# A change to a kernel

A Trainium2 kernel in raw Bass. Each change is traced through the code before it is run; then its result is given, and at the end why.

## The inputs

From the reference program:

~~~python
D_MODEL = 1024
BATCH = 1
SEQ = 256
DEPTH = 2
N_EVEN = (DEPTH + 1) // 2
N_ODD = DEPTH // 2
EPS = 1e-6
GLA_HEADS = 4
GLA_DK = 64
GLA_DV = 128
GLA_RANK = 16
GLA_TAU = 16.0
GLA_CHUNK = 64
GLA_QK = GLA_HEADS * GLA_DK
GLA_V = GLA_HEADS * GLA_DV
SWA_HEADS = 8
SWA_KV_HEADS = 2
SWA_HEAD_DIM = 64
SWA_GROUP = SWA_HEADS // SWA_KV_HEADS
WINDOW = 128
SWA_BLOCK = 128
SWA_Q = SWA_HEADS * SWA_HEAD_DIM
SWA_KV = SWA_KV_HEADS * SWA_HEAD_DIM
N_BUCKETS = 32
MAX_DISTANCE = 128
IN_SPLITS = (GLA_QK, GLA_QK, GLA_V, GLA_V, GLA_RANK, SWA_Q, SWA_KV, SWA_KV)
IN_COLS = GLA_QK + GLA_QK + GLA_V + GLA_V + GLA_RANK + SWA_Q + SWA_KV + SWA_KV
MIX_OUT = GLA_V + SWA_Q
POOL_WINDOWS = (2, 4, 8, 16)
POOL_GROUP = D_MODEL // 4
D_FF = 4 * D_MODEL
DEPTH_2 = 1
PLE_DIM = 256
MOBA_HEADS = 8
MOBA_HEAD_DIM = D_MODEL // 16
MOBA_WIDTH = MOBA_HEADS * MOBA_HEAD_DIM
MOBA_BLOCK = 256
MOBA_TOPK = 3
MOBA_Q_CHUNK = 64
RET_HEADS = 4
RET_HEAD_DIM = D_MODEL // 8
RET_CHUNK = 256
def setup_inputs(seed=0):
    out = dict(first_inputs(seed))
    for name, value in second_inputs(seed + 1).items():
        if name != "x":
            out[name + "_2"] = value
    return out
def setup_inputs(seed=0):
    import zlib
    import numpy as np
    out = dict(_drawn_inputs(seed))
    spreads = {}
    factors = {'gla_b_gate': 6.075,
     'gla_norm_w': 5.666,
     'attn_sinks': 8.0,
     'attn_norm_2': 3.161,
     'ret_norm_2': 7.448,
     'ffn_norm_2': 11.904,
     'conv_b_2': 31.371,
     'ple_norm_2': 200.0,
     'final_norm_2': 23.822,
     'p_2': 8.0,
     'w_ple_2': 8.0,
     'w_ple_gate_2': 8.0}
    for name, (base, spread) in spreads.items():
        noise = np.random.default_rng([zlib.crc32(name.encode()), seed]).standard_normal(out[name].shape)
        drawn = base * np.exp(spread * noise) if base else spread * noise
        out[name] = __import__('jax').numpy.asarray(drawn.astype(out[name].dtype))
    for name, factor in factors.items():
        out[name] = (out[name] * factor).astype(out[name].dtype)
    return out
~~~

## The kernel

This version passes the check below. Parts that the changes do not touch are left out, as marked.

~~~python
from contextlib import ExitStack
import concourse.bass as bass
from concourse import mybir
P = 128
F32 = mybir.dt.float32
F32R = mybir.dt.float32r
I32 = mybir.dt.int32
ALU = mybir.AluOpType
ACT = mybir.ActivationFunctionType
AX_X = mybir.AxisListType.X
S = 256
D = 1024
DT = D // P
COLS = 256
KT = 8
# ... lines 16 to 32 left out
N_IN2, N_OUT2, N_FFN, N_FDOWN, N_PLE, N_PLEG = 78, 92, 96, 118, 130, 131
N_ALL = 135
FDOWN_KT = (8, 8, 6)
U_POOL, U_UP, U_IN2, U_OUT2, U_FFN, U_PLE, U_PLEG = 29, (13, 33), 49, 63, 67, 89, 93
C_ID, C_ANTI, C_HOT, C_MASK, C_DIST, C_DECAY, C_CNT = 0, 128, 256, 384, 512, 768, 1792
C_ALL = C_CNT + 4 * POOL_PAD
V_NORM, V_ADAB, V_FINAL, V_ATTN2, V_FFN2, V_PLE2, V_FINAL2 = 0, 32, 128, 136, 144, 152, 160
V_RET, V_PSCALE, V_CONVB, V_GLAW, V_BGATE, V_CONVW, V_C = 168, 172, 180, 202, 203, 205, 271
V_ALL = 279
# ... lines 42 to 44 left out
def spread(ap, n):
    return bass.AP(ap.tensor, ap.offset, [list(ap.ap[0]), [0, n], *[list(x) for x in ap.ap[1:]]])
# ... lines 47 to 53 left out
def build(nc, x, c, norm_w, ada_w, ada_b, attn_w_in, gla_w_gate, gla_b_gate, gla_norm_w, attn_sinks,
# ... lines 55 to 73 left out
    GLR_COL = 1536
    ctx = ExitStack()
    with ctx:
        def sb(name, shape, dt=F32, scope=ctx):
            return scope.enter_context(nc.sbuf_tensor(name, shape, dt))
        def sem(name):
            return ctx.enter_context(nc.semaphore(name))
# ... lines 81 to 88 stand in the diff
        HN = [sb(f"HN{s}", [P, 2, S]) for s in range(2)]
        sq_sum = sb("sq_sum", [P, 2, S])
        sq = sb("sq", [P, 2, S])
        ln_ms = sb("ln_ms", [P, S])
        rstd = sb("rstd", [P, S])
        ones = sb("ones", [P, P])
        eps6 = sb("eps6", [P, 1])
# ... lines 96 to 98 left out
        V = sb("V", [P, V_ALL])
# ... lines 100 to 137 left out
        with ExitStack() as gated:
            f_hi = sb("f_hi", [P, F2T, S], F32R, gated)
            f_lo = sb("f_lo", [P, F2T, S], F32R, gated)
            UP = sb("UP", [P, 2, 2 + S], F32, gated)
# ... lines 142 to 144 left out
            SG = sb("SG", [P, 2, S], F32, gated)
# ... lines 146 to 176 left out
        G = [ctx.enter_context(nc.psum_tensor(f"G{n}", [P, 512], F32)) for n in range(4)]
        A = [ctx.enter_context(nc.psum_tensor(f"A{n}", [P, 512], F32)) for n in range(4)]
        def halves(bank):
            return bank[:, :].rearrange("p (t s) -> p t s", t=2)
        def sems(*names):
            return [sem(n) for n in names]
        consts_in, vecs_in, x_in, small_in, glr_in, table_out, table_in, decay_in, p_in, out_done = sems(
            "consts_in", "vecs_in", "x_in", "small_in", "glr_in", "table_out", "table_in", "decay_in",
            "p_in", "out_done")
        raw_full = sems(*(f"raw_full{n}" for n in range(RAW)))
        ada_full = sems(*(f"ada_full{n}" for n in range(3)))
        early_full = sems(*(f"early_full{n}" for n in range(6)))
        hi_done, lo_done, block_used, ada_used = sems("hi_done", "lo_done", "block_used", "ada_used")
        g_free = sems(*(f"g_free{n}" for n in range(4)))
        a_full = sems(*(f"a_full{n}" for n in range(4)))
        a_free = sems(*(f"a_free{n}" for n in range(4)))
        down_half, down_free0, down_free1 = sems("down_half", "down_free0", "down_free1")
        dve_step, act_step, pe_step = sems("dve_step", "act_step", "pe_step")
        norm_ready, hhi_ready, h_ready, ssq_ready, rstd_ready, ms5_scaled = sems(
            "norm_ready", "hhi_ready", "h_ready", "ssq_ready", "rstd_ready", "ms5_scaled")
        acc_clear, mod_ready, setup_ready, c_sigmoid = sems("acc_clear", "mod_ready", "setup_ready", "c_sigmoid")
        g_split, g_ready, max_ready, prob_ready, prob_scaled, mix_ready = sems(
            "g_split", "g_ready", "max_ready", "prob_ready", "prob_scaled", "mix_ready")
        z_ready, decay_ready, exp_ready, gla_ready, osq_ready, ors_ready = sems(
# ... lines 201 to 208 stand in the diff
        def take(name, bank):
            USE[name] = (bank, uses[bank])
            uses[bank] += 1
        def take_attention(r, v):
            if v < ATT_UNITS:
                take(f"scores{r}{v}", v % 2)
            if 1 <= v <= ATT_UNITS:
# ... lines 216 to 246 left out
        def bank_empty(pe, name):
# ... lines 248 to 250 left out
            return A[bank]
        def bank_done(name, ins):
            ins.then_inc(a_full[USE[name][0]], 1)
        def bank_full(eng, name):
            bank, before = USE[name]
            eng.wait_ge(a_full[bank], before + 1)
            return A[bank]
        def bank_read(name, ins):
            ins.then_inc(a_free[USE[name][0]], 1)
# ... lines 260 to 267 stand in the diff
        @block.sync
        def _(sp):
            def load(n, src, i=0):
                if n >= RAW:
                    sp.wait_ge(lo_done, n - RAW + 1 + i * 4)
                sp.dma_start(raw[n % RAW][:, 0:k_tiles(n), :], src).then_inc(raw_full[n % RAW], 16)
            with nc.allow_non_contiguous_dma(reason="weight blocks"):
                sp.dma_start(C[:, 0:C_DECAY], shape_consts[:, 0:C_DECAY]).then_inc(consts_in, 16)
                sp.dma_start(C[:, C_DECAY:], shape_consts[:, C_CNT:C_ALL]).then_inc(consts_in, 16)
                rows = [(norm_w.rearrange("l s (t p) -> (l s t) p", p=P), 32, 0, 0),
                        (ada_b.rearrange("l s (t p) -> (l s t) p", p=P), 96, 0, 32)]
                at = 0
# ... lines 280 to 287 left out
                for r, count, slot, at in rows:
                    sp.dma_start(vrows[at:at + count, slot, :], r).then_inc(vecs_in, 16)
                sp.dma_start(x_rows, x[0].rearrange("(k p) d -> p k d", p=P)).then_inc(x_in, 16)
                sp.dma_start(rb[:, :], rel_bias).then_inc(small_in, 16)
                sp.dma_start(w_gla[:, :], gla_w_gate[0]).then_inc(small_in, 16)
                sp.dma_start(sinks[:, :], bass.AP(attn_sinks.tensor, attn_sinks.offset, [[0, P], [1, HEADS]])
                             ).then_inc(small_in, 16)
                sp.dma_start(g_raw[:, :, :], w_in[:, :, GLR_COL:GLR_COL + 16]).then_inc(glr_in, 16)
                bank_was_read(sp, "table")
                sp.dma_start(scratch.ap(), t8[:, :]).then_inc(table_out, 16)
                sp.wait_ge(table_out, 16)
                sp.dma_start(hankel[:, :, :],
                             bass.AP(scratch, 0, [[1, P], [HANKEL, HEADS], [1, S]])).then_inc(table_in, 16)
                for j, col in enumerate(ATTN_COLS):
                    if 1 <= j < RAW:
                        sp.wait_ge(ada_used, (14, 16, 17)[j - 1])
# ... lines 304 to 316 left out
                for j in range(14):
                    load(N_IN2 + j, w_in2[:, :, j * COLS:(j + 1) * COLS])
                    if j == 4:
                        sp.wait_ge(h_ready, 4 * SPLIT["n5"] + 1)
                        sp.dma_start(DECAY, shape_consts[:, C_DECAY:C_CNT].rearrange(
                            "p (h s) -> p h s", h=4)).then_inc(decay_in, 16)
                for j in range(4):
                    load(N_OUT2 + j, w_out2[:, :, j * COLS:(j + 1) * COLS])
                with sp.Fori(0, 5) as i:
                    for j in range(4):
                        w = w_up2 if j % 2 == 0 else w_gate2
                        load(N_FFN + j, w[:, :, bass.ds(i * 2 * COLS + (j // 2) * COLS, COLS)], i)
# ... lines 329 to 335 stand in the diff
                        load(N_FDOWN + 3 * g + j,
                             w_down2[:, j * KT:j * KT + FDOWN_KT[j], g * COLS:(g + 1) * COLS])
                sp.wait_ge(lo_done, N_PLE - RAW + 1)
                sp.dma_start(raw[N_PLE % RAW][:, :, :].rearrange("p (k g) n -> p k (g n)", k=2), w_ple
                             ).then_inc(raw_full[N_PLE % RAW], 16)
                for j in range(4):
                    load(N_PLEG + j, w_pleg[:, :, j * COLS:(j + 1) * COLS])
                for k in range(2):
                    sp.wait_ge(rows_dve, k + 1)
                    sp.wait_ge(rows_act, k + 1)
                    sp.dma_start(out[0, k * P:(k + 1) * P, :], orow[:, k, :]).then_inc(out_done, 16)
                sp.wait_ge(out_done, 32)
        @block.gpsimd
        def _(pool):
            def load(m, slot, k, part):
                pool.dma_start(ada_raw[slot][:, :], ada[m][:, k, part * D:(part + 1) * D]).then_inc(
                    ada_full[slot], 16)
            for t in range(3 * DT):
                part, k = first_block(t)
                if t == 3:
                    pool.wait_ge(vecs_in, 16 * 14)
                if 3 <= t < 9:
                    pool.dma_start(early[t - 3], ada[0][:, k, part * D:(part + 1) * D]).then_inc(
# ... lines 359 to 363 left out
            def load_at(m, part, i):
                pool.dma_start(ada_raw[part][:, :],
                               ada[m][:, bass.ds(i, 1), part * D:(part + 1) * D].rearrange(
                                   "p a n -> p (a n)")).then_inc(ada_full[part], 16)
            for m in (1, 2):
                for part in range(3):
                    pool.wait_ge(ada_used, 3 * DT * m + part - 2)
# ... lines 371 to 375 left out
                with pool.Fori(1, DT) as i:
                    for part in range(3):
                        pool.wait_ge(ada_used, i * 3 + (3 * DT * m + part - 2))
                        load_at(m, part, i)
            with pool.Fori(0, DT) as i:
                for part in range(2):
                    pool.wait_ge(ada_used, i * 2 + (9 * DT + part - 1))
# ... lines 383 to 387 left out
        def _(pe):
# ... lines 389 to 393 left out
            def block_ready(n, i=0):
                pe.wait_ge(lo_done, n + 1 + i * 4)
            def g_empty(u, i=0):
                if u >= 4:
                    pe.wait_ge(g_free[u % 4], u // 4 + i)
            def feature_tile(n, dst, cols, kts, hi, lo, start=True, stop=True, split=None):
                for a, (kb, ka) in enumerate(kts):
                    if split and a % 2 == 0:
                        pe.wait_ge(h_ready, 4 * SPLIT[split] + a // 2 + 1)
                    last = product(dst, w_hi[n % 2][:, kb, cols], w_lo[n % 2][:, kb, cols],
                                   hi[:, ka, :], lo[:, ka, :], start and a == 0, stop and a == len(kts) - 1)
                return last
            def feature_block(n, u, split=None, i=0, order=range(KT)):
                block_ready(n, i)
                g_empty(u, i)
# ... lines 409 to 414 stand in the diff
                    toks = slice(k * P, k * P + P)
                    pe.matmul(dst, h_hi[:, t, toks], w_hi[n % 2][:, t, cols], start=t == 0, stop=False)
                    pe.matmul(dst, h_hi[:, t, toks], w_lo[n % 2][:, t, cols], start=False, stop=False)
                    last = pe.matmul(dst, h_lo[:, t, toks], w_hi[n % 2][:, t, cols], start=False,
                                     stop=t == KT - 1)
                return last
            def token_block(n, u):
                block_ready(n)
                g_empty(u)
                for k in range(2):
                    last = token_tile(n, halves(G[u % 4])[:, k, :], k, slice(0, COLS))
                last.then_inc(block_used, 1)
            def mean_square(norm, squares=sq_sum):
                pe.wait_ge(ssq_ready, SQUARES[norm])
                dst = bank_empty(pe, f"ms{norm}")
                for m in range(2):
                    last = pe.matmul(dst[:, 0:S], ones[:, :], squares[:, m, :], start=m == 0, stop=m == 1)
                bank_done(f"ms{norm}", last)
# ... lines 433 to 445 left out
            def attention(r, v):
# ... lines 447 to 458 left out
                if 1 <= v <= ATT_UNITS:
# ... lines 460 to 462 left out
                    for e in range(2):
                        for k in range(w % 2 + 1):
                            at = (2 * e + k) * P
# ... lines 466 to 504 left out
            last = feature_tile(0, G[0][:, 0:S], slice(0, P), [(k, k) for k in range(KT)], h_hi, h_lo,
                                split="n0")
# ... lines 507 to 549 left out
            for m in range(2):
                for k in range(2):
                    at = (2 * m + k) * P
# ... lines 553 to 585 left out
            for m in range(2):
                dst = bank_empty(pe, f"go{m}")
                for e in range(2):
                    h = 2 * m + e
                    for k in range(2):
                        at = e * S + k * P
                        last = pe.matmul(dst[:, at:at + P], GV[:, k, h * P:h * P + P], AM[:, k, h, :],
                                         start=True, stop=False, skip_group_check=True)
                        for ch in range(max(2 * k, 1), 2 * k + 2):
                            at = e * S + ch * 64
# ... lines 596 to 607 left out
            def up(layer):
                with pe.Fori(0, 4) as i:
                    for j in range(4):
                        feature_block(N_UP[layer] + j, U_UP[layer] + j, i=i,
                                      split=("n1", "n3")[layer] if j == 0 else None)
            def down(layer):
                with pe.Fori(0, 4) as i:
                    for j in range(4):
# ... lines 616 to 618 left out
                        for m in range(2):
                            if j == 0:
                                pe.wait_ge((down_free0, down_free1)[m], i + (5 * layer + 1))
# ... lines 622 to 626 left out
                        last.then_inc(block_used, 1)
# ... lines 628 to 637 left out
            for g in range(4):
                g_empty(U_POOL + g)
                for m in range(2):
                    if m == 0:
                        pe.wait_ge(h_ready, 4 * SPLIT["pool"] + g + 1)
                    last = feature_tile(N_POOL, halves(G[(U_POOL + g) % 4])[:, m, :], slice(m * P, m * P + P),
                                        [(2 * g, 2 * g), (2 * g + 1, 2 * g + 1)], h_hi, h_lo)
            last.then_inc(block_used, 1)
# ... lines 646 to 666 left out
            for j in range(3, 14):
# ... lines 668 to 671 left out
                for v, blocks in ((0, (0, 2)), (2, (4,)), (4, (1, 3)), (6, (5,))):
                    if j - 3 == v:
                        for u in (U_IN2 + n for n in blocks):
                            pe.wait_ge(g_free[u % 4], u // 4 + 1)
                if j < 13:
                    attention(1, j - 3)
                if j == 12:
                    for u in range(U_IN2 + 8, U_IN2 + 12):
                        pe.wait_ge(g_free[u % 4], u // 4 + 1)
# ... lines 681 to 693 left out
            for name, src in (("rm", GG), ("rv", OSQ)):
                for m in range(2):
                    if name == "rm":
                        bank_was_read(pe, f"ro{m}")
                    else:
                        pe.wait_ge(osq_ready, 2 + m + 1)
                    dst = bank_empty(pe, f"{name}{m}")
                    bank_done(f"{name}{m}", pe.matmul(halves(dst), ones[:, :], src[:, 2 * m:2 * m + 2, :],
# ... lines 702 to 713 stand in the diff
                    block_ready(n)
                    pe.wait_ge(f_ready, (4, 8, 11)[j])
                    for m in range(2):
                        if j == 0:
                            pe.wait_ge((down_free0, down_free1)[m], 11 + g)
                        last = feature_tile(n, A[m][:, 0:S], slice(m * P, m * P + P),
                                            [(k, KT * j + k) for k in range(FDOWN_KT[j])], f_hi, f_lo,
# ... lines 721 to 723 left out
                    last.then_inc(block_used, 1)
# ... lines 725 to 729 left out
                            last = pe.transpose(dst[:, t * S + k * P:t * S + k * P + P],
                                                p_rows[:, k, t * P:t * P + P], ident)
                    bank_done("pt", last)
            pe.wait_ge(p_ready, 1)
            block_ready(N_PLE)
            for g in range(4):
                g_empty(U_PLE + g)
# ... lines 737 to 743 stand in the diff
                pe.wait_ge(fin_ready, q + 1)
                dst = bank_empty(pe, f"out{q}")
                for k in range(2):
                    for t in range(2):
                        at = (2 * k + t) * P
                        last = pe.transpose(dst[:, at:at + P], X[:, 2 * q + t, k * P:k * P + P], ident)
                bank_done(f"out{q}", last)
            for j in range(4):
                feature_block(N_PLEG + j, U_PLEG + j, split="n7" if j == 0 else None)
# ... lines 753 to 766 left out
        def _(dve):
            chain = Chain(dve, dve_step)
            ada_at = [0]
            def split_lo(n, i=0):
                k = k_tiles(n)
                dve.wait_ge(hi_done, n + 1 + i * 4)
                dve.tensor_tensor(w_lo[n % 2][:, 0:k, :], raw[n % RAW][:, 0:k, :],
                                  w_hi[n % 2][:, 0:k, :].bitcast(F32), ALU.subtract).then_inc(lo_done, 1)
            def ada_block(m, k, part, i=0):
                dve.wait_ge(ada_full[part], 16 * (DT * m + k - 1) + i * 32)
                if m < 3:
                    dve.wait_ge(ada_used, 3 * (DT * m + k) + part - 2 + i * 6)
                elif part < 2:
                    dve.wait_ge(ada_used, 9 * DT + 2 * k + part - 1 + i * 4)
# ... lines 781 to 790 left out
            def ada_first(t):
                part, k = first_block(t)
# ... lines 793 to 803 left out
                else:
                    dve.scalar_tensor_tensor(out=ada_acc[:, part, :], in0=src,
                                             scalar=c_silu[:, k:k + 1], in1=ada_acc[:, part, :],
                                             op0=ALU.mult, op1=ALU.add).then_inc(ada_used, 1)
# ... lines 808 to 835 left out
            def residual_pair(n, u, t, gate, squares=True):
                dve.wait_ge(block_used, n + 1)
                src = halves(G[u % 4])
                if gate is None:
                    ins = dve.tensor_tensor(X[:, t:t + 2, :], src, X[:, t:t + 2, :], ALU.add)
                else:
                    for m in range(2):
                        ins = dve.scalar_tensor_tensor(out=X[:, t + m, :], in0=src[:, m, :],
                                                       scalar=gate[:, t + m:t + m + 1], in1=X[:, t + m, :],
                                                       op0=ALU.mult, op1=ALU.add)
                ins.then_inc(g_free[u % 4], 1)
                if squares:
                    dve.wait_ge(g_free[u % 4], u // 4 + 1)
                    add_squares(t, t == 0)
            def clear_sums():
                dve.memset(sq_sum[:, 0, :], 0.0).then_inc(down_free0, 1)
                dve.memset(sq_sum[:, 1, :], 0.0).then_inc(down_free1, 1)
            def residual_tile(phase, n, g, m, gate, i=0):
                if m == 0:
                    dve.wait_ge(down_half, 4 * phase + g + 1 + i)
                else:
# ... lines 857 to 870 stand in the diff
                                             scalar=final_sq[:, bass.ds(at, 1)], in1=HN[1][:, m, :],
                                             op0=ALU.mult, op1=ALU.add)
                dve.tensor_tensor(sq_sum[:, m, :], sq_sum[:, m, :], sq[:, m, :], ALU.add
                                  ).then_inc(ssq_ready, 1)
            def low_pair(split, p, src, position=None, shift=None):
                position = p if position is None else position
                dve.wait_ge(hhi_ready, 4 * SPLIT[split] + position + 1)
                hi = h_hi[:, 2 * p:2 * p + 2, :].bitcast(F32)
# ... lines 879 to 885 left out
                ins.then_inc(h_ready, 1)
            def norm(split, k, gain, shift=None, roots=rstd):
                dve.wait_ge(rstd_ready, k + 1)
                for p in range(5):
                    if p < 4:
                        if p >= 2:
                            dve.wait_ge(h_ready, 4 * SPLIT[split] + p - 1)
                        for m in range(2):
                            t = 2 * p + m
                            ins = dve.scalar_tensor_tensor(out=HN[p % 2][:, m, :], in0=X[:, t, :],
                                                           scalar=gain[:, t:t + 1], in1=roots[:, :],
                                                           op0=ALU.mult, op1=ALU.mult)
                        ins.then_inc(norm_ready, 1)
                    if p >= 1:
                        dve.wait_ge(norm_ready, 4 * NORMED[split] + p)
                        low_pair(split, p - 1, HN[(p - 1) % 2][:, :, :], shift=shift)
            def norm_in_place(k, gain):
                dve.wait_ge(rstd_ready, k + 1)
# ... lines 904 to 1077 left out
            def mlp(layer):
# ... lines 1079 to 1082 left out
                with dve.Fori(0, 4) as i:
                    done = 0
                    for j in range(4):
# ... lines 1086 to 1092 left out
                        at = bass.ds(i * 8 + 2 * j, 2)
# ... lines 1094 to 1127 left out
            for g in range(5):
                if g < 4:
# ... lines 1130 to 1138 left out
                    if g >= 2:
                        dve.wait_ge(h_ready, 4 * SPLIT["pool"] + g - 1)
# ... lines 1141 to 1146 left out
                    dve.tensor_tensor(hn[:, :, 0:POOL_PAD], head, H[:, tiles, POOL_PAD:2 * POOL_PAD],
                                      ALU.subtract).then_inc(norm_ready, 1)
                if g >= 1:
                    dve.wait_ge(norm_ready, 4 * NORMED["pool"] + g)
# ... lines 1151 to 1160 left out
            dve.wait_ge(rstd_ready, 5)
            bank_read("ms5", dve.tensor_tensor(ln_ms5[:, :], src[:, 0:S], rstd[:, :], ALU.mult))
            bank_was_read(dve, "ms5")
            dve.tensor_tensor(ln_ms5[:, :], ln_ms5[:, :], rstd[:, :], ALU.mult).then_inc(ms5_scaled, 1)
# ... lines 1165 to 1184 left out
            for m in range(2):
                u = U_IN2 + 12 + m
                dve.wait_ge(g_free[u % 4], u // 4 + 1)
# ... lines 1188 to 1196 left out
            for m in range(2):
                dve.wait_ge(ors_ready, 2 + m + 1)
                mix = MIX[:, 4 + 2 * m:6 + 2 * m, :]
                for e in range(2):
                    h = 2 * m + e
                    ins = dve.scalar_tensor_tensor(out=MIX[:, 4 + h, :], in0=GG[:, h, :],
                                                   scalar=V[:, V_RET + h:V_RET + h + 1], in1=RO[:, h, :],
                                                   op0=ALU.mult, op1=ALU.mult)
                chain(ins)
                dve.tensor_tensor(mix, mix, RG[:, 2 * m:2 * m + 2, :], ALU.mult).then_inc(mix_ready, 1)
# ... lines 1207 to 1226 stand in the diff
                chain(ins)
                for tap in (1, 0):
                    for m in range(2):
                        ins = dve.scalar_tensor_tensor(out=CV[:, m, :], in0=UP[:, m, tap:tap + S],
                                                       scalar=vec(V_CONVW + tap * F2T, m), in1=CV[:, m, :],
                                                       op0=ALU.mult, op1=ALU.add)
                    if tap:
                        chain(ins)
                ins.then_inc(conv_ready, 1)
            def gated_gate(j, i=0):
                u, p = U_FFN + j, j // 2
                dve.wait_ge(gelu_ready, p + 1 + i * 2)
                dve.wait_ge(block_used, N_FFN + j + 1 + i * 4)
# ... lines 1240 to 1258 stand in the diff
                        split_lo(N_FDOWN + 3 * g + j + 2)
                for m in range(2):
# ... lines 1261 to 1277 stand in the diff
                add_squares(2 * j, j == 0)
                for t in (2 * j, 2 * j + 1):
                    ins = dve.tensor_scalar(X[:, t, :], X[:, t, :], V[:, V_FINAL2 + t:V_FINAL2 + t + 1], None,
                                            ALU.mult)
                ins.then_inc(fin_ready, 1)
            dve.wait_ge(token_rstd, 1)
# ... lines 1284 to 1290 left out
        def _(act):
            chain = Chain(act, act_step)
            def split_hi(n, i=0):
                k = k_tiles(n)
                act.wait_ge(raw_full[n % RAW], 16 * (n // RAW + 1) + i * 16)
                if n >= 2:
                    act.wait_ge(block_used, n - 1 + i * 4)
                act.activation(w_hi[n % 2][:, 0:k, :], raw[n % RAW][:, 0:k, :], ACT.Copy
                               ).then_inc(hi_done, 1)
            def root(norm):
                src = bank_full(act, f"ms{norm}")
                bank_read(f"ms{norm}", act.activation(ln_ms[:, :], src[:, 0:S], ACT.Ln, bias=eps6[:, 0:1],
                                                      scale=1.0 / D))
                bank_was_read(act, f"ms{norm}")
                act.activation(rstd[:, :], ln_ms[:, :], ACT.Exp, scale=-0.5).then_inc(rstd_ready, 1)
            def high_norm(split, shift=None):
                for p in range(4):
                    act.wait_ge(norm_ready, 4 * NORMED[split] + p + 1)
                    src = HN[p % 2]
                    if shift is None:
                        ins = act.activation(h_hi[:, 2 * p:2 * p + 2, :], src[:, :, :], ACT.Copy)
                    else:
                        for m in range(2):
                            t = 2 * p + m
                            ins = act.activation(h_hi[:, t, :], src[:, m, :], ACT.Identity,
                                                 bias=shift[:, t:t + 1])
                    ins.then_inc(hhi_ready, 1)
            def high_mix(p):
                act.activation(h_hi[:, 2 * p:2 * p + 2, :], MIX[:, 2 * p:2 * p + 2, :], ACT.Copy
                               ).then_inc(hhi_ready, 1)
            def leave(n, u, dst, scale=1.0):
                act.wait_ge(block_used, n + 1)
                act.activation(dst, halves(G[u % 4]), ACT.Copy, scale=scale).then_inc(g_free[u % 4], 1)
            def silu_parts(n, u, sigmoid, plain):
                act.wait_ge(block_used, n + 1)
                act.activation(plain, halves(G[u % 4]), ACT.Copy)
                act.activation(sigmoid, halves(G[u % 4]), ACT.Sigmoid).then_inc(g_free[u % 4], 1)
# ... lines 1328 to 1356 left out
            act.activation(c_tmp[:, :], V[:, V_C:V_C + DT], ACT.Sigmoid).then_inc(c_sigmoid, 1)
# ... lines 1358 to 1436 left out
            def mlp(layer):
                start = chain.count
                with act.Fori(0, 4) as i:
                    chain.looped = i * 4
                    for j in range(4):
                        n, u = N_UP[layer] + j, U_UP[layer] + j
                        split_hi(n + 2, i)
                        act.wait_ge(block_used, n + 1 + i * 4)
                        act.wait_ge(lo_done, n + 2 + i * 4)
                        act.activation(relu[j % 2][:, :, :], halves(G[u % 4]), ACT.Relu
                                       ).then_inc(g_free[u % 4], 1)
                        act.wait_ge(g_free[u % 4], u // 4 + 1 + i)
                        chain(act.activation(relu[j % 2][:, :, :], relu[j % 2][:, :, :], ACT.Square))
                        act.activation(u_hi[:, bass.ds(i * 8 + 2 * j, 2), :], relu[j % 2][:, :, :],
                                       ACT.Copy).then_inc(uhi_ready, 1)
# ... lines 1452 to 1463 left out
            for g in range(4):
                act.wait_ge(norm_ready, 4 * NORMED["pool"] + g + 1)
                act.activation(h_hi[:, 2 * g:2 * g + 2, :], HN[g % 2][:, :, :], ACT.Copy
                               ).then_inc(hhi_ready, 1)
            for g in range(4):
                u = U_POOL + g
                act.wait_ge(g_free[u % 4], u // 4 + 1)
# ... lines 1471 to 1480 left out
            act.activation(rstd5[:, :], ln_ms5[:, :], ACT.Exp, scale=-0.5).then_inc(rstd_ready, 1)
# ... lines 1482 to 1497 left out
            for p in range(2):
                high_mix(p)
            for m in range(2):
                src = bank_full(act, f"ro{m}")
                bank_read(f"ro{m}", act.activation(GG[:, 2 * m:2 * m + 2, :], halves(src), ACT.Copy))
            head_roots(("rv0", "rv1"), eps5)
# ... lines 1504 to 1548 stand in the diff
                leave(N_PLE, U_PLE + g, PE8[:, 2 * g:2 * g + 2, :])
            for j in range(4):
# ... lines 1551 to 1560 stand in the diff
                                 scale=1.0 / D))
            act.activation(t_rstd[:, :], t_ln[:, :], ACT.Exp, scale=-0.5).then_inc(token_rstd, 1)
            act.wait_ge(token_rstd, 1)
            for k in range(2):
                for q in (0, 1):
                    src = bank_full(act, f"out{q}")
                    ins = act.activation(orow[:, k, 2 * q * P:2 * (q + 1) * P], halves(src)[:, k, :],
                                         ACT.Identity, scale=t_rstd[:, k:k + 1])
# ... lines 1569 to 1597 left out
def kernel(**inputs):
# ... lines 1599 to 1603 left out
    arrays, args = {}, []
    for name in [*_INS, "shape_consts"]:
        a = _np.ascontiguousarray(inputs[name]) if name in inputs else shape_constants()
        arrays[f"in_{name}_dram"] = a
        args.append(nc.dram_tensor(f"in_{name}_dram", a.shape, _mybir.dt.from_np(a.dtype), kind="ExternalInput").ap())
    for i, (shape, dtype) in enumerate(_OUTS):
        dt = _mybir.dt.from_np(_np.dtype(dtype))
        args.append(nc.dram_tensor(f"out_{i}_dram", shape, dt, kind="ExternalOutput").ap())
# ... lines 1612 to 1615 left out
~~~

## The check

Each version is built for the chip and then run in the instruction-level simulator with its race detector on. The run must end, and the outputs must be finite and agree with the reference within bounds. A version can fail by a data race, a semaphore race, a deadlock, NaN or inf, wrong values, a read of memory that it has not written, or a refusal by the build. The simulator fills memory that was never written with NaN and refuses most reads of bytes that still belong to an earlier tile.

## Change 1, to the kernel above

~~~diff
--- before.py
+++ after.py
@@ -81,8 +81,12 @@
         raw = [sb(f"raw{s}", [P, KT, COLS]) for s in range(RAW)]
         w_hi = [sb(f"w_hi{s}", [P, KT, COLS], F32R) for s in range(2)]
         w_lo = [sb(f"w_lo{s}", [P, KT, COLS], F32R) for s in range(2)]
-        ada_raw = [sb(f"ada_raw{s}", [P, D]) for s in range(3)]
-        ada_acc = sb("ada_acc", [P, 3, D])
+        with ExitStack() as loads:
+            ada_raw = [sb(f"ada_raw{s}", [P, D], F32, loads) for s in range(3)]
+            ada_acc = sb("ada_acc", [P, 3, D], F32, loads)
+        e_hi = sb("e_hi", [P, DT, S], F32R)
+        e_lo = sb("e_lo", [P, DT, S], F32R)
+        e_rest = sb("e_rest", [P, 2, D])
         X = sb("X", [P, DT, S])
         h_hi = sb("h_hi", [P, DT, S], F32R)
         h_lo = sb("h_lo", [P, DT, S], F32R)
@@ -201,8 +205,8 @@
             "z_ready", "decay_ready", "exp_ready", "gla_ready", "osq_ready", "ors_ready")
         uhi_ready, u_ready, pool_normed, pool_shifted, pool_squared = sems(
             "uhi_ready", "u_ready", "pool_normed", "pool_shifted", "pool_squared")
-        pads_ready, conv_ready, gelu_ready, fhi_ready, f_ready = sems(
-            "pads_ready", "conv_ready", "gelu_ready", "fhi_ready", "f_ready")
+        conv_ready, gelu_ready, fhi_ready, f_ready = sems("conv_ready", "gelu_ready", "fhi_ready", "f_ready")
+        e6_hi, e6_ready, x_ready, sg_ready = sems("e6_hi", "e6_ready", "x_ready", "sg_ready")
         phi_ready, p_ready, fin_ready, token_ms, token_rstd, rows_dve, rows_act = sems(
             "phi_ready", "p_ready", "fin_ready", "token_ms", "token_rstd", "rows_dve", "rows_act")
         USE, uses = {}, [0] * 4
@@ -260,8 +264,8 @@
         def bank_was_read(eng, name):
             bank, before = USE[name]
             eng.wait_ge(a_free[bank], before + 1)
-        SPLIT = {"n0": 0, "mix0": 1, "n1": 2, "pool": 3, "n3": 4, "n5": 5, "mix1": 6, "n6": 7, "n7": 8}
-        NORMED = {"n0": 0, "n1": 1, "pool": 2, "n3": 3, "n5": 4, "n6": 5, "n7": 6}
+        SPLIT = {"n0": 0, "mix0": 1, "n1": 2, "pool": 3, "n3": 4, "n5": 5, "mix1": 6, "n7": 7}
+        NORMED = {"n0": 0, "n1": 1, "pool": 2, "n3": 3, "n5": 4}
         def k_tiles(n):
             return FDOWN_KT[(n - N_FDOWN) % 3] if N_FDOWN <= n < N_PLE else KT
         block = ctx.enter_context(nc.Block())
@@ -329,7 +333,7 @@
                 for j in (20, 21):
                     w = w_up2 if j % 2 == 0 else w_gate2
                     load(N_FFN + j, w[:, :, 10 * COLS:11 * COLS])
-                sp.wait_ge(h_ready, 4 * SPLIT["n6"] + 1)
+                sp.wait_ge(e6_ready, 4)
                 sp.dma_start(p_rows[:, :, :], p_2[0, 0].rearrange("(k p) d -> p k d", p=P)).then_inc(p_in, 16)
                 for g in range(4):
                     for j in range(3):
@@ -409,6 +413,27 @@
                 for m in range(2):
                     last = feature_tile(n, halves(G[u % 4])[:, m, :], slice(m * P, m * P + P),
                                         [(k, k) for k in order], h_hi, h_lo, split=split if m == 0 else None)
+                last.then_inc(block_used, 1)
+            def early_block(n, u, ready, steps, norms=()):
+                block_ready(n)
+                g_empty(u)
+                dst = halves(G[u % 4])
+                for ks in (range(6), range(6, 8)):
+                    for m in range(2):
+                        cols = slice(m * P, m * P + P)
+                        for k in ks:
+                            if m == 0 and k % 2 == 0:
+                                pe.wait_ge(ready, steps[k // 2])
+                            wh, wl = w_hi[n % 2][:, k, cols], w_lo[n % 2][:, k, cols]
+                            o = dst[:, m, :]
+                            pe.matmul(o, wh, e_hi[:, k, :], start=m == 0 and k == 0, stop=False,
+                                      skip_group_check=True)
+                            pe.matmul(o, wh, e_lo[:, k, :], start=False, stop=False, skip_group_check=True)
+                            last = pe.matmul(o, wl, e_hi[:, k, :], start=False, stop=k == 7,
+                                             skip_group_check=True)
+                    if ks[0] == 0:
+                        for args in norms:
+                            mean_square(*args)
                 last.then_inc(block_used, 1)
             def token_tile(n, dst, k, cols):
                 for t in range(KT):
@@ -702,12 +727,19 @@
                                                       start=True, stop=True))
             for j in range(4):
                 feature_block(N_OUT2 + j, U_OUT2 + j, split="mix1" if j == 0 else None)
-            mean_square(6)
+            def gated_block(j, i=0):
+                n, u = N_FFN + j, U_FFN + j
+                block_ready(n, i)
+                g_empty(u, i)
+                for m in range(2):
+                    last = feature_tile(n, halves(G[u % 4])[:, m, :], slice(m * P, m * P + P),
+                                        [(k, k) for k in range(KT)], e_hi, e_lo)
+                last.then_inc(block_used, 1)
+            early_block(N_FFN, U_FFN, e6_ready, (1, 2, 3, 4), ((6,),))
+            gated_block(1)
             with pe.Fori(0, 5) as i:
-                for j in range(4):
-                    feature_block(N_FFN + j, U_FFN + j, i=i, split="n6" if j == 0 else None)
-            for j in (20, 21):
-                feature_block(N_FFN + j, U_FFN + j)
+                for j in range(2, 6):
+                    gated_block(j, i)
             for g in range(4):
                 for j in range(3):
                     n = N_FDOWN + 3 * g + j
@@ -737,7 +769,7 @@
                 for m in range(2):
                     last = feature_tile(N_PLE, halves(G[(U_PLE + g) % 4])[:, m, :], slice(m * P, m * P + P),
                                         [(g, 0), (4 + g, 1)], p_hi, p_lo)
-                if g == 0:
+                if g == 1:
                     mean_square(7)
             last.then_inc(block_used, 1)
             def turn_out(q):
@@ -857,14 +889,19 @@
                     dve.wait_ge(block_used, n + 1 + i * 4)
                 at = i * 2 + (2 * g + m)
                 xt = X[:, bass.ds(at, 1), :].rearrange("p a s -> p (a s)")
+                free = (down_free0, down_free1)[m]
                 if gate is None:
-                    ins = dve.tensor_tensor(xt, A[m][:, 0:S], xt, ALU.add)
+                    part = HN[0][:, m, :]
+                    dve.tensor_tensor(part, A[m][:, 0:S], rstd[:, :], ALU.mult).then_inc(free, 1)
+                    dve.wait_ge(free, 5 * phase + g + 2 + i)
+                    ins = dve.tensor_tensor(xt, part, xt, ALU.add)
+                    ins.then_inc(x_ready, 1)
+                    dve.wait_ge(x_ready, 2 * g + m + 1)
                 else:
                     ins = dve.scalar_tensor_tensor(out=xt, in0=A[m][:, 0:S], scalar=gate[:, bass.ds(at, 1)],
                                                    in1=xt, op0=ALU.mult, op1=ALU.add)
-                free = (down_free0, down_free1)[m]
-                ins.then_inc(free, 1)
-                dve.wait_ge(free, 5 * phase + g + 2 + i)
+                    ins.then_inc(free, 1)
+                    dve.wait_ge(free, 5 * phase + g + 2 + i)
                 chain(dve.tensor_tensor(sq[:, m, :], xt, xt, ALU.mult))
                 if phase == 1:
                     dve.scalar_tensor_tensor(out=HN[1][:, m, :], in0=sq[:, m, :],
@@ -1207,20 +1244,29 @@
                 dve.wait_ge(mix_ready, 2 + m + 1)
             for m in range(2):
                 low_pair("mix1", 2 + m, MIX[:, 4 + 2 * m:6 + 2 * m, :])
-            for j in range(3):
-                split_lo(N_OUT2 + j + 2)
+            def low_scaled(t, hi, lo, gain):
+                return dve.scalar_tensor_tensor(out=lo[:, t, :], in0=X[:, t, :], scalar=gain[:, t:t + 1],
+                                                in1=hi[:, t, :].bitcast(F32), op0=ALU.mult, op1=ALU.subtract)
+            for j in range(4):
+                if j < 3:
+                    split_lo(N_OUT2 + j + 2)
                 residual_pair(N_OUT2 + j, U_OUT2 + j, 2 * j, None)
-            residual_pair(N_OUT2 + 3, U_OUT2 + 3, 6, None)
-            norm("n6", 6, V[:, V_FFN2:V_FFN2 + DT])
+                dve.wait_ge(e6_hi, j + 1)
+                for t in (2 * j, 2 * j + 1):
+                    ins = low_scaled(t, e_hi, e_lo, V[:, V_FFN2:V_FFN2 + DT])
+                ins.then_inc(e6_ready, 1)
+            split_lo(N_OUT2 + 5)
+            dve.wait_ge(rstd_ready, 7)
             clear_sums()
-            dve.memset(UP[:, :, 0:2], 0.0).then_inc(pads_ready, 1)
-            split_lo(N_OUT2 + 5)
+            dve.memset(UP[:, :, 0:2], 0.0)
             def gated_up(j, i=0):
                 u = U_FFN + j
+                dve.wait_ge(block_used, N_FFN + j + 1 + i * 4)
+                dve.tensor_tensor(UP[:, :, 2:], halves(G[u % 4]), spread(rstd[:, :], 2), ALU.mult
+                                  ).then_inc(g_free[u % 4], 1)
                 dve.wait_ge(g_free[u % 4], u // 4 + 1 + i)
                 def vec(base, m):
-                    return V[:, bass.ds(i * 4 + (base + 2 * (j // 2) + m), 1)] if j < 20 else \
-                        V[:, base + 20 + m:base + 21 + m]
+                    return V[:, bass.ds(i * 4 + (base + 2 * (j // 2) + m), 1)]
                 for m in range(2):
                     ins = dve.tensor_scalar(CV[:, m, :], UP[:, m, 2:], vec(V_CONVW + 2 * F2T, m),
                                             vec(V_CONVB, m), ALU.mult, ALU.add)
@@ -1240,19 +1286,19 @@
                 dve.tensor_tensor(GU[:, :, :], halves(G[u % 4]), GU[:, :, :], ALU.mult
                                   ).then_inc(g_free[u % 4], 1)
                 dve.wait_ge(fhi_ready, p + 1 + i * 2)
-                at = bass.ds(i * 4 + 2 * p, 2) if j < 20 else slice(20, 22)
+                at = bass.ds(i * 4 + 2 * p, 2)
                 dve.tensor_tensor(f_lo[:, at, :], GU[:, :, :], f_hi[:, at, :].bitcast(F32), ALU.subtract
                                   ).then_inc(f_ready, 1)
+            for j in range(2):
+                split_lo(N_FFN + j + 2)
+                (gated_gate if j % 2 else gated_up)(j)
             start = chain.count
             with dve.Fori(0, 5) as i:
                 chain.looped = i * 4
-                for j in range(4):
+                for j in range(2, 6):
                     split_lo(N_FFN + j + 2, i)
                     (gated_gate if j % 2 else gated_up)(j, i)
             chain.looped, chain.count = 0, start + 20
-            for j in (20, 21):
-                split_lo(N_FFN + j + 2)
-                (gated_gate if j % 2 else gated_up)(j)
             for g in range(4):
                 for j in range(3):
                     if j < 2:
@@ -1261,17 +1307,24 @@
                     residual_tile(2, N_FDOWN + 3 * g + 2, g, m, None)
                     ssq[0] += 1
                 split_lo(N_FDOWN + 3 * g + 4)
+                dve.wait_ge(hhi_ready, 4 * SPLIT["n7"] + g + 1)
+                for t in (2 * g, 2 * g + 1):
+                    ins = low_scaled(t, h_hi, h_lo, V[:, V_PLE2:V_PLE2 + DT])
+                ins.then_inc(h_ready, 1)
                 if g == 0:
                     dve.wait_ge(phi_ready, 1)
                     dve.tensor_tensor(p_lo[:, :, :], p_t[:, :, :], p_hi[:, :, :].bitcast(F32), ALU.subtract
                                       ).then_inc(p_ready, 1)
-            norm("n7", 7, V[:, V_PLE2:V_PLE2 + DT])
             split_lo(N_PLE + 2)
+            dve.wait_ge(rstd_ready, 8)
             for j in range(4):
                 if j < 2:
                     split_lo(N_PLEG + j + 2)
                 u = U_PLEG + j
-                dve.wait_ge(g_free[u % 4], u // 4 + 1)
+                dve.wait_ge(block_used, N_PLEG + j + 1)
+                dve.tensor_tensor(HN[j % 2][:, :, :], halves(G[u % 4]), spread(rstd[:, :], 2), ALU.mult
+                                  ).then_inc(g_free[u % 4], 1)
+                dve.wait_ge(sg_ready, j + 1)
                 chain(dve.tensor_tensor(SG[:, :, :], SG[:, :, :], PE8[:, 2 * j:2 * j + 2, :], ALU.mult))
                 chain(dve.tensor_tensor(X[:, 2 * j:2 * j + 2, :], X[:, 2 * j:2 * j + 2, :], SG[:, :, :],
                                         ALU.add))
@@ -1504,45 +1557,48 @@
             for m in range(2):
                 act.wait_ge(mix_ready, 2 + m + 1)
                 high_mix(2 + m)
+            def high_scaled(t, hi, gain):
+                return act.activation(hi[:, t, :], X[:, t, :], ACT.Identity, scale=gain[:, t:t + 1])
             for j in range(4):
-                split_hi(N_OUT2 + j + 2)
+                if j < 3:
+                    split_hi(N_OUT2 + j + 2)
+                u = U_OUT2 + j
+                act.wait_ge(g_free[u % 4], u // 4 + 1)
+                for t in (2 * j, 2 * j + 1):
+                    ins = high_scaled(t, e_hi, V[:, V_FFN2:V_FFN2 + DT])
+                ins.then_inc(e6_hi, 1)
+            split_hi(N_OUT2 + 5)
             root(6)
-            high_norm("n6")
             act.preload_act_table(ACT.Gelu_apprx_tanh)
-            def gated_up(j, i=0):
-                u, p = U_FFN + j, j // 2
-                act.wait_ge(block_used, N_FFN + j + 1 + i * 4)
-                act.activation(UP[:, :, 2:], halves(G[u % 4]), ACT.Copy).then_inc(g_free[u % 4], 1)
             def gated_gate(j, i=0):
                 u, p = U_FFN + j, j // 2
                 act.wait_ge(conv_ready, p + 1 + i * 2)
                 act.activation(GU[:, :, :], CV[:, :, :], ACT.Gelu_apprx_tanh).then_inc(gelu_ready, 1)
                 act.wait_ge(g_free[u % 4], u // 4 + 1 + i)
-                at = bass.ds(i * 4 + 2 * p, 2) if j < 20 else slice(20, 22)
+                at = bass.ds(i * 4 + 2 * p, 2)
                 act.activation(f_hi[:, at, :], GU[:, :, :], ACT.Copy).then_inc(fhi_ready, 1)
-            act.wait_ge(pads_ready, 1)
+            for j in range(2):
+                split_hi(N_FFN + j + 2)
+            gated_gate(1)
             with act.Fori(0, 5) as i:
-                for j in range(4):
+                for j in range(2, 6):
                     split_hi(N_FFN + j + 2, i)
                     if j % 2:
                         gated_gate(j, i)
-                    else:
-                        gated_up(j, i)
-            split_hi(N_FFN + 22)
-            gated_up(20)
-            split_hi(N_FFN + 23)
-            gated_gate(21)
             act.preload_act_table_set(ROOTS)
             for g in range(4):
                 for j in range(3):
                     split_hi(N_FDOWN + 3 * g + j + 2)
+                act.wait_ge(x_ready, 2 * g + 2)
+                for t in (2 * g, 2 * g + 1):
+                    ins = high_scaled(t, h_hi, V[:, V_PLE2:V_PLE2 + DT])
+                ins.then_inc(hhi_ready, 1)
                 if g == 0:
                     src = bank_full(act, "pt")
                     bank_read("pt", act.activation(p_t[:, :, :], halves(src), ACT.Copy))
                     bank_was_read(act, "pt")
                     act.activation(p_hi[:, :, :], p_t[:, :, :], ACT.Copy).then_inc(phi_ready, 1)
             root(7)
-            high_norm("n7")
             act.preload_act_table(ACT.Sigmoid)
             split_hi(N_PLE + 2)
             for g in range(4):
@@ -1551,10 +1607,10 @@
                 if j < 2:
                     split_hi(N_PLEG + j + 2)
                 u = U_PLEG + j
-                act.wait_ge(block_used, N_PLEG + j + 1)
+                act.wait_ge(g_free[u % 4], u // 4 + 1)
                 if j:
                     act.wait_ge(ssq_ready, SQUARES[7] + j)
-                act.activation(SG[:, :, :], halves(G[u % 4]), ACT.Sigmoid).then_inc(g_free[u % 4], 1)
+                act.activation(SG[:, :, :], HN[j % 2][:, :, :], ACT.Sigmoid).then_inc(sg_ready, 1)
             act.preload_act_table_set(ROOTS)
             act.wait_ge(token_ms, 1)
             chain(act.activation(t_ln[:, :], G[(U_PLEG + 4) % 4][:, 0:2], ACT.Ln, bias=eps6[:, 0:1],
~~~

### Trace

**Step 1, the hunks.**
- Allocation: `ada_raw` and `ada_acc` move into a scope `loads` that closes at once; `e_hi`, `e_lo` and `e_rest` follow.
- Semaphores: `pads_ready` goes; `e6_hi`, `e6_ready`, `x_ready`, `sg_ready` come. `SPLIT` loses n6 (n7 becomes 7); `NORMED` loses n6 and n7.
- Sync: the `p_rows` load waits on `e6_ready` 4.
- PE: new `early_block` and `gated_block`; FFN runs as blocks 0, 1, then five trips of j=2..5; `mean_square(7)` moves to g==1.
- DVE: `residual_tile` with no gate multiplies by `rstd` through `HN[0]`; `low_scaled` replaces norms n6 and n7; `gated_up` evacuates PSUM with `rstd`; the PLE gate evacuates into `HN[j%2]`.
- ACT: `high_scaled` replaces `high_norm`; `gated_up` goes; the sigmoid reads `HN`.

**Step 2, space and overlay.** Old bytes per partition: 3×4096 + 3×4096 = 24576. New: `e_hi` 8192, `e_lo` 8192, `e_rest` 8192, also 24576. No growth. `e_hi` lies over `ada_raw[0..1]`, `e_lo` over `ada_raw[2]` and the first row of `ada_acc`. Could ada traffic still be live? ACT first writes `e_hi` after `act.wait_ge(g_free[u % 4], u // 4 + 1)` for u=63, an increment DVE makes in `residual_pair` of OUT2. DVE consumes each ada DMA into `ada_raw` after `ada_full`, and the modulation it produces feeds earlier sublayers. The exact lines that turn `ada_acc` into vectors are left out, but layer 1's MLP precedes OUT2, so nothing printed leaves a late reader. `e_rest` is never accessed.

**Step 3, producing e.** For j=0, u=63, bank 3, the wait is 16; uses 3, 7, ..., 63 are 16, so it means DVE finished `X` tiles 0 and 1. ACT writes `e_hi` and increments `e6_hi` on the second tile. DVE waits `e6_hi` j+1, and it has already waited its own `g_free`, so `X` is complete. `e_lo = X*gain - e_hi` follows, with `e6_ready` j+1. For j=3, u=66, bank 2, wait 17: uses 2..66 are 17. ACT reading tiles of pair j while DVE writes pair j+1 touches disjoint bytes. The operands are SBUF with a `[P,1]` scale, legal on both engines.

**Step 4, can this handoff deadlock?** ACT at j=2 does `split_hi(96)`, which needs `block_used` 95, so block 94 is done; DVE `split_lo(96)` follows, giving PE `lo_done` 97 for FFN block 0. PE needs e6_ready 1, 2, 3 for k 0..5, then `mean_square(6)`, which needs the squares of residual pair 3; that needs block 95, already issued. Then e6_ready 4 depends on ACT, which at j=3 waits only on `g_free`. `split_hi(97)` needs block 95, `root(6)` needs ms6, and DVE waits `rstd_ready` 7 after `split_lo(97)`. Every wait points backward, so there is no cycle.

**Step 5, PSUM in `early_block`.** Both m halves lie in one 2 KiB bank, and the order is m0 k0-5, m1 k0-5, m0 k6-7, m1 k6-7. `start=m==0 and k==0` fires once. The Trainium skill's PSUM page says a first_mm clears bits for the whole bank, and a later matmul without it overwrites where the bit is clear. So the first m=1 matmul overwrites and sets; the later k=6,7 add. The ms6 matmul uses an A bank. `g_empty(67)` needs g_free[3] of 16, met by residual 0.

**Step 6, FFN loop counts.** Block 0 and 1 with i=0, then j=2..5 with i*4: 2+20=22 blocks. ACT's last split is N_FFN+7+16 = N_FFN+23 = N_FDOWN+1; `k_tiles(103)` gives 8, equal to FDOWN_KT[0] and [1]. The down loop resumes at N_FDOWN+2. `conv_ready` at i=1, j=3 wants 1+1+2=4: one before the loop, two in trip 0, one at j=2 makes 4. At i=4, j=5, p=2, `at` is 16+4=20, covering tiles 20 and 21. `f_ready` totals 11, which matches `(4, 8, 11)`. `bass.ds` with plain integers already occurs in `residual_tile` with i=0 in the passing version. DVE chain: two per `gated_up`, four per trip, and `start` is read after the peeled one, so `start + 20` is right.

**Step 7, waits in the peeled part.** ACT `split_hi(99)` needs `block_used` 98, so block 97 is done; PE's `gated_block(1)` needs `lo_done` 98 and bank 0 of use 64, both supplied earlier. DVE's `gated_up(0)` needs block 96. `gated_gate(1)` needs ACT's gelu, which needs `conv_ready` 1. This clears.

**Step 8, UP pads without a semaphore.** `dve.memset(UP[:, :, 0:2], 0.0)` has no increment now. The skill's VectorE page warns that a same-engine read after write needs a semaphore or an intervening DVE op. The first read of columns 0 and 1 comes at taps 1 and 0, after the `split_lo` op, the `UP` write with its `g_free` increment, DVE's wait on that, and a chain. The strict DVE queue puts the memset before the awaited op, which closes it. ACT no longer writes `UP`, so overwriting it is a DVE-only matter, behind `gelu_ready`.

**Step 9, arithmetic.** Is a root missing on the gate half? `gated_gate` multiplies GU by raw PSUM. The factor is per token, and `residual_tile` applies `rstd` to the down product, so it is restored once. The up half needs it before conv and gelu, and `spread(rstd[:, :], 2)` supplies it per token on [P,2,256]. For PLE the gate is scaled before the sigmoid. All are algebraically exact. `rstd` is overwritten only by `root(7)`, after ms7, which waits for squares of every tile, so after every read. Each tensor_tensor has one PSUM input.

**Step 10, down phase.** `free` rises to 12+g, and the wait is 5*2+g+2. PE may then overwrite A[m], whose only read is done. `x_ready` reaches 2g+m+1 and DVE waits it before squaring; ACT waits 2g+2. `HN[0]` is reused only after that add. `h_hi` was last read by OUT2. ACT writes `hhi_ready` 28+g+1 and DVE waits the same; seven splits of four make 28. ACT's `split_hi(3g+4)` before it needs block 3g+2. The gate argument of the phase 0 and 1 calls is left out; the gated branch keeps its old instructions.

**Step 11, tail.** `clear_sums` follows `rstd_ready` 7, so ms6 has read `sq_sum`. PE runs PLE g=0,1, then ms7, without needing ACT: uses 89..92 wait on FFN's frees. ACT's `root(7)` then proceeds. `split_lo(132)` waits on ACT after PLE, which PE completes unaided. PLEG j: DVE frees bank use 93 (24 uses of bank 1), ACT reads `HN[j%2]`, and `sg_ready` j+1 gates both the SG read and `HN` reuse at j+2. SG's rewrite still waits `SQUARES[7] + j`.

**Step 12, `p_rows`.** The load comes after FFN loads 20 and 21, which wait on late `lo_done` values, so `e6_ready` 4 is long met; the wait still implies that the OUT2 matmuls are done.

**Step 13, weighing.** No fault was found. The riskiest new access is ACT's `e_hi` write over the ada DMA slots, closed by `act.wait_ge(g_free[u % 4], u // 4 + 1)` after all ada use by DVE. The remaining doubt lies in omitted lines that may read the overlaid buffers or call `residual_tile`. The forecast is a pass.

Verdict before the run: it passes the check (chance of passing: 86 in 100).

### Result

The version passed the check.

## Why change 1 passed

A near version deadlocked:

~~~text
DeadlockException: Deadlock detected!
simulate(): machine quiescent with 7 timeline(s) still parked — deadlock:
  Core 0: DVE waits for ACT, ACT waits for SP, SP waits for DVE.
  The program has branches, so an instruction said to be still to come may never run.
  Core 0: DVE is stuck at I-6362 (TensorTensor, kernel.py:805): hi_done (Sem123) is 118 and must be >= 119. ACT I-7372 (Activation, kernel.py:1351) adds 1 on each pass of its loop, and ACT is stuck in that loop at I-7398; 18 more instructions would add to it.
[cut]
~~~

From that version to this one:

~~~diff
--- before.py
+++ after.py
@@ -265,6 +265,6 @@
             bank, before = USE[name]
             eng.wait_ge(a_free[bank], before + 1)
-        SPLIT = {"n0": 0, "mix0": 1, "n1": 2, "pool": 3, "n3": 4, "n5": 5, "mix1": 6, "n6": 7, "n7": 8}
-        NORMED = {"n0": 0, "n1": 1, "pool": 2, "n3": 3, "n5": 4, "n6": 5, "n7": 6}
+        SPLIT = {"n0": 0, "mix0": 1, "n1": 2, "pool": 3, "n3": 4, "n5": 5, "mix1": 6, "n7": 7}
+        NORMED = {"n0": 0, "n1": 1, "pool": 2, "n3": 3, "n5": 4}
         def k_tiles(n):
             return FDOWN_KT[(n - N_FDOWN) % 3] if N_FDOWN <= n < N_PLE else KT
@@ -334,5 +334,5 @@
                     w = w_up2 if j % 2 == 0 else w_gate2
                     load(N_FFN + j, w[:, :, 10 * COLS:11 * COLS])
-                sp.wait_ge(h_ready, 4 * SPLIT["n6"] + 1)
+                sp.wait_ge(e6_ready, 4)
                 sp.dma_start(p_rows[:, :, :], p_2[0, 0].rearrange("(k p) d -> p k d", p=P)).then_inc(p_in, 16)
                 for g in range(4):
~~~

The easiest place to break is SP's wait in front of the `p_rows` load. The change drops `norm("n6", ...)`, so after mix1 `h_ready` stands at 4 × 7 = 28. Its next increment is the `ins.then_inc(h_ready, 1)` that DVE makes in the down phase, after `residual_tile` for g=0.

SP loads the down blocks, from N_FDOWN = 118 on, only after that wait. The near version still held `sp.wait_ge(h_ready, 4 * SPLIT["n6"] + 1)`, which is 29. DVE cannot make 29 without block 118, and SP does not load 118 before 29.

The message shows this ring. DVE lacks `hi_done` 119, which is `split_lo(118)` in the FFN loop's last trip (96+4+2+16). ACT waits for SP, likely on `raw_full` in `split_hi`, and SP waits for DVE.

The passing line is `sp.wait_ge(e6_ready, 4)`. Its four increments come from the OUT2 loop, before any down block.

The renumbering also matters. With `"n7": 8`, `hhi_ready` would have to reach 33 at g=0, while ACT's increments end at 32. That second hang was not run. With n7 = 7 the wait is 29, which ACT makes in the same g.

The rule comes from the code: a wait must be met by increments that do not depend on what follows it.

On a chip. No chip run of this version is shown, and a pass in the simulator leaves that open.

The trace in hindsight. The forecast was right. Step 12 touched the deciding line and called `e6_ready` 4 "long met", which is true, but it did not ask what order the old `h_ready` wait would have imposed. Step 10's "seven splits of four make 28" holds the other half and checks `n7` as 7.

Step 11 says PE runs PLE g=0,1 and ms7 "without needing ACT". PE waits `p_ready` and `lo_done` 131, which rest on ACT's `phi_ready` and `split_hi(130)`; both precede `root(7)`, so no ring forms.

Step 13 ranked the `e_hi` overlay as riskiest. Step 2 rested partly on left-out `ada_acc` lines; the pass settles that doubt for the simulator.

To carry over. When a change removes a producer of a counted semaphore, recompute every wait on that count, queues that only load included, and check that the increment now meeting it does not need data issued after the wait.
